# A change to a kernel

A Trainium2 kernel in Tile. Each change is traced through the code before it is run; then its result is given, and at the end why.

## The inputs

From the reference program:

~~~python
D_MODEL = 1024
BATCH = 1
SEQ = 1024
DEPTH = 1
CHUNK = 64
N_BRANCH = 4
BRANCH_W = D_MODEL // N_BRANCH
RMS_EPS = 1e-6
NEG_BIG = -1e30
LOG_FLOOR = 1e-30
HG_HEADS = 4
HG_DK = 128
HG_DV = BRANCH_W // HG_HEADS
POOL_WINDOWS = (2, 4, 8, 16)
POOL_GROUP = BRANCH_W // len(POOL_WINDOWS)
SA_HEADS = 4
SA_DH = BRANCH_W // SA_HEADS
IDX_HEADS = 8
IDX_DH = 64
TOPK_MAX = 256
Q_BLOCK = 128
N_MEM = 256
MEM_HEADS = 4
MEM_DH = BRANCH_W // MEM_HEADS
D_FF = -(-8 * D_MODEL // (3 * 256)) * 256
SPLIT_SIZES = (HG_HEADS * HG_DK, HG_HEADS * HG_DK, BRANCH_W, BRANCH_W,
               BRANCH_W,
               SA_HEADS * SA_DH, SA_DH, SA_DH,
               IDX_HEADS * IDX_DH, IDX_DH, IDX_HEADS,
               MEM_HEADS * MEM_DH)
N_IN = sum(SPLIT_SIZES)
kernel_name = "hybrid_hgrn2_pool_dsa_memxattn_block"
F32 = jnp.float32
_drawn_inputs = setup_inputs
def setup_inputs(seed: int = 0) -> dict:
    key = jax.random.key(seed)
    ks = jax.random.split(key, 18)
    L, D = DEPTH, D_MODEL
    nrm = lambda k, shape, fan: jax.random.normal(k, shape, F32) * (fan ** -0.5)
    gain = lambda k, shape: 1.0 + 0.1 * jax.random.normal(k, shape, F32)
    return {
        "x": jax.random.normal(ks[0], (BATCH, SEQ, D), F32),
        "mem": jax.random.normal(ks[1], (BATCH, N_MEM, D), F32),
        "lb_logits": jax.random.normal(ks[2], (L, HG_HEADS * HG_DK), F32),
        "w_in": nrm(ks[3], (L, D, N_IN), D),
        "w_gate": nrm(ks[4], (L, N_BRANCH, D, D), D),
        "w_branch": nrm(ks[5], (L, N_BRANCH, BRANCH_W, D), BRANCH_W),
        "w_out": nrm(ks[6], (L, D, D), D),
        "hgrn_norm": gain(ks[7], (L, BRANCH_W)),
        "pool_w": nrm(ks[8], (L, len(POOL_WINDOWS), POOL_GROUP, POOL_GROUP), POOL_GROUP),
        "pool_scale": gain(ks[9], (L, BRANCH_W)),
        "w_mem_kv": nrm(ks[10], (L, D, 2 * MEM_HEADS * MEM_DH), D),
        "norm_mem": gain(ks[11], (L, D)),
        "norm_mix_pre": gain(ks[12], (L, D)),
        "norm_mix_post": gain(ks[13], (L, D)),
        "norm_ffn_pre": gain(ks[14], (L, D)),
        "norm_ffn_post": gain(ks[15], (L, D)),
        "w_ffn_gate_up": nrm(ks[16], (L, D, 2 * D_FF), D),
        "w_ffn_down": nrm(ks[17], (L, D_FF, D), D_FF),
    }
def setup_inputs(seed=0):
    import zlib
    import numpy as np
    out = dict(_drawn_inputs(seed))
    spreads = {}
    factors = {'norm_mem': 4.606, 'hgrn_norm': 3.432, 'pool_scale': 2.802}
    for name, (base, spread) in spreads.items():
        noise = np.random.default_rng([zlib.crc32(name.encode()), seed]).standard_normal(out[name].shape)
        drawn = base * np.exp(spread * noise) if base else spread * noise
        out[name] = __import__('jax').numpy.asarray(drawn.astype(out[name].dtype))
    for name, factor in factors.items():
        out[name] = (out[name] * factor).astype(out[name].dtype)
    return out
~~~

## The kernel

This version passes the check below. Parts that the changes do not touch are left out, as marked.

~~~python
from contextlib import ExitStack
import numpy as np
import concourse.bass as bass
import concourse.tile as tile
from concourse import mybir
from concourse.masks import make_identity
from concourse._compat import with_exitstack
F32 = mybir.dt.float32
F32R = mybir.dt.float32r
U8 = mybir.dt.uint8
AF = mybir.ActivationFunctionType
OP = mybir.AluOpType
AX = mybir.AxisListType
D = 1024
T = 1024
HT = 512
NK = D // 128
CH = 64
N_IN = 3016
D_FF = 2816
EPS = 1e-6
NEG = -1e30
POOL_K = (3, 7)
DROPPED = -3e38
C_HQ, C_HF, C_HI, C_HG, C_PZ = 0, 512, 1024, 1280, 1536
C_SQ, C_SK, C_SV, C_IQ, C_IK, C_IW, C_MQ = 1792, 2048, 2112, 2176, 2688, 2752, 2760
BR_A, BR_B, BR_C, BR_M = 0, 1, 2, 3
@with_exitstack
def tile_hybrid_block(ctx, tc, x, x_t, mem_t, cols, w_in, w_gate, w_branch, w_out, hgrn_norm,
# ... lines 30 to 35 left out
    sb = ctx.enter_context(tc.tile_pool(name="sb", bufs=1))
    ps = ctx.enter_context(tc.tile_pool(name="ps", bufs=1, space=bass.MemoryType.PSUM))
    dr = ctx.enter_context(tc.tile_pool(name="dr", bufs=1, space=bass.MemoryType.DRAM))
    CLASSES = {"b16": 5, "b8": 4, "b4": 6, "t2": 3, "pj": 2}
    def st(shape, dt=F32, name=None, bufs=1, tag=None):
        return sb.tile(shape, dt, name=name, tag=tag or name, bufs=CLASSES.get(tag, bufs))
    PSUM_BUFS = {"A": 4, "B": 2, "C": 2}
    def pt(tag):
        return ps.tile([128, 512], F32, name="ps" + tag, tag="ps" + tag, bufs=PSUM_BUFS[tag])
    def f32(ap):
        return ap.bitcast(F32)
    dma = nc.sync.dma_start
    def debug(name, ap):
        if dbg is not None and name in dbg:
            dma(dbg[name], ap)
# ... lines 51 to 53 left out
    def bcast_row(src, n):
        return bass.AP(tensor=src.tensor, offset=src.offset, ap=[[0, 128], [1, n]])
    masks = st([128, 6, 32], U8, name="masks")
    def build_masks():
        for l in range(6):
            m = st([128, 128], name="mtmp", tag="t2")
# ... lines 60 to 71 left out
            for r in range(4):
                rs = slice(32 * r, 32 * r + 32)
                nc.vector.tensor_copy(masks[rs, l, :], m[rs, rs])
    biasc = st([128, 256], name="biasc")
    invc = st([128, 2, 16], name="invc")
    def build_consts():
        nc.gpsimd.memset(biasc, 0.0)
        nc.gpsimd.memset(biasc[0:64, 192:256], NEG)
        for g in range(4):
            w = 2 << g
            r0 = 64 * (g % 2)
            nc.gpsimd.memset(invc[r0:r0 + 64, g // 2, :], 1.0 / w)
            for t in range(w - 1):
                nc.gpsimd.memset(invc[r0:r0 + 64, g // 2, t:t + 1], 1.0 / (t + 1))
        for z in (hstate, zhalo, att, att32):
            nc.gpsimd.memset(z, 0.0)
# ... lines 88 to 92 left out
    poolw = st([128, 2, 2, 128], F32R, name="poolw")
    def load_small():
        dma(hgain, bcast_row(hgrn_norm, 256))
        lg = st([128, 8], name="lg")
# ... lines 97 to 113 left out
    h1d = [dr.tile([128, D], F32, name=f"h1d{i}", tag=f"h1d{i}") for i in range(8)]
    skd = st([128, 2, T], F32R, name="skd", tag="b8")
    ikh = dr.tile([128, 2, HT], F32, name="ikh", tag="ikh")
    mkd = dr.tile([128, 2, 2, 256], F32, name="mkd", tag="mkd")
    vgd = dr.tile([128, 2, 4, 256], F32, name="vgd", tag="vgd")
# ... lines 119 to 125 left out
    att32 = st([128, 4, 32], name="att32")
    def copy(o, i):
        nc.scalar.activation(o, i, AF.Copy)
    def split_ps(p, hi, lo):
        nc.scalar.activation(hi, p, AF.Copy)
        nc.vector.tensor_tensor(lo, p, f32(hi), op=OP.subtract)
    def twice_silu(o, t, p):
        nc.scalar.activation(t, p, AF.Tanh, scale=0.5)
        nc.vector.scalar_tensor_tensor(o, t, 1.0, p, op0=OP.add, op1=OP.mult)
    def pow_half(ms, w=1):
        r = st([128, 8], name="rstd", bufs=6)
        nc.gpsimd.tensor_tensor(r[:, 0:w], ms, mhalf[:, 0:w], op=OP.pow)
        return r
    def rstd_of(ss, n, w=1):
        ms = st([128, 8], name="ms", bufs=6)
        nc.vector.tensor_scalar(ms[:, 0:w], ss, 1.0 / n, EPS, op0=OP.mult, op1=OP.add)
        return pow_half(ms[:, 0:w], w)
    def mean_eps(ss):
        ms = st([128, 1], name="mse", bufs=10)
        nc.vector.tensor_scalar(ms, ss, 1.0 / D, EPS, op0=OP.mult, op1=OP.add)
        return ms
    def rstd_two(ms0, s1):
        ms = st([128, 8], name="ms", bufs=6)
        nc.vector.tensor_scalar(ms[:, 0:1], s1, 1.0 / D, ms0, op0=OP.mult, op1=OP.add)
        return pow_half(ms[:, 0:1])
    def square_sum(src, junk, name="ss"):
        ss = st([128, 1], name=name, bufs=10)
        nc.scalar.activation(junk, src, AF.Square, accum_out=ss)
        return ss
    def norm_gain(dst, src, gain, junk=None):
        ss = square_sum(src, dst if junk is None else junk)
        r = rstd_of(ss, D)
        nc.vector.scalar_tensor_tensor(dst, src, r[:, 0:1], gain, op0=OP.mult, op1=OP.mult)
    def transpose_in(xn, hi, lo, c0, tag):
        for g in range(2):
            p = pt(tag)
            pv = p.rearrange("p (a b) -> p a b", a=4)
            for a in range(4):
                k = 4 * g + a
                nc.tensor.transpose(pv[:, a, :], xn[:, k * 128:(k + 1) * 128], ident)
            split_ps(pv, hi[:, 4 * g:4 * g + 4, c0:c0 + 128], lo[:, 4 * g:4 * g + 4, c0:c0 + 128])
    side = []
    side_tag = ["A"]
    def spt():
        return pt(side_tag[0])
    def step_side():
        for e in list(side):
            for _ in range(e[1]):
                if next(e[0], "end") == "end":
                    side.remove(e)
                    break
    def start(gen, rate=1):
        e = [gen, rate]
        side.append(e)
        return e
    def need(e):
        if e in side:
            for _ in e[0]:
                pass
            side.remove(e)
    class Unit:
        def __init__(self, loads, shape, mm, evac=None, pre=None, proj=None):
            self.loads, self.shape, self.mm, self.evac = loads, shape, mm, evac
            self.pre, self.proj, self.hold, self.pieces = pre, proj, 0, 1
        def load(self):
            a, b = self.shape
            raw = st([128, 1024], name="raw", bufs=3)
            self.raw = raw[:, 0:a * b].rearrange("p (a b) -> p a b", a=a)
            for c0, c1, src in self.loads:
                dma(self.raw[:, :, c0:c1], src)
        def pload(self):
            if self.proj is not None:
                self.praw = st([128, 2, 128], name="praw", bufs=3)
                dma(self.praw, self.proj)
        def split(self):
            a, b = self.shape
            hi = st([128, 1024], F32R, name="wh", bufs=3)
            lo = st([128, 1024], F32R, name="wl", bufs=3)
            self.hi = hi[:, 0:a * b].rearrange("p (a b) -> p a b", a=a)
            self.lo = lo[:, 0:a * b].rearrange("p (a b) -> p a b", a=a)
            n = a // self.pieces
            for k in range(0, a, n):
                r = slice(k, k + n)
                eng = nc.vector if k % (2 * n) else nc.gpsimd
                nc.scalar.activation(self.hi[:, r], self.raw[:, r], AF.Copy)
                eng.tensor_tensor(self.lo[:, r], self.raw[:, r], f32(self.hi[:, r]), op=OP.subtract)
        def psplit(self):
            if self.proj is not None:
                pj = st([128, 2, 2, 128], F32R, name="pjw", tag="pj")
                self.phi, self.plo = pj[:, 0], pj[:, 1]
                nc.scalar.activation(self.phi, self.praw, AF.Copy)
                nc.gpsimd.tensor_tensor(self.plo, self.praw, f32(self.phi), op=OP.subtract)
    def kview(w, k0, nk, c0, n):
        return bass.AP(tensor=w.tensor, offset=w.offset + k0 * 128 * w.shape[1] + c0,
                       ap=[[w.shape[1], 128], [128 * w.shape[1], nk], [1, n]])
    def fm_mm(u, p, xh, xl, n=HT, whi=None, wlo=None, nk=NK, n0=0):
        whi = u.hi if whi is None else whi
        wlo = u.lo if wlo is None else wlo
        ns = slice(n0, n)
        for k in range(nk):
            nc.tensor.matmul(p[:, ns], whi[:, k, :], xh[:, k, ns], start=(k == 0), stop=False)
            nc.tensor.matmul(p[:, ns], whi[:, k, :], xl[:, k, ns], start=False, stop=False)
            nc.tensor.matmul(p[:, ns], wlo[:, k, :], xh[:, k, ns], start=False, stop=(k == nk - 1))
    def fm_unit(w, cols, evac, x_of, n=HT, pre=None, tag="B"):
        loads, o = [], 0
        for c, wd in cols:
            loads.append((o, o + wd, kview(w, 0, NK, c, wd)))
            o += wd
        def mm(u):
            u.p = pt(tag)
            fm_mm(u, u.p, *x_of(), n)
        return Unit(loads, (NK, 128), mm, evac and (lambda u: evac(u.p)), pre=pre)
    def by_token_halves(u0, u1, x_of):
        ev0, ev1 = u0.evac, u1.evac
        def mm0(u):
            u.p = pt("B")
        def mm1(u):
            u.p = pt("B")
            for n0 in (0, 256):
                for v in (u0, u1):
                    fm_mm(v, v.p, *x_of(), n0 + 256, n0=n0)
        u0.mm, u1.mm, u1.hold = mm0, mm1, 1
        u0.evac, u1.evac = None, lambda u: [ev0(u0), ev1(u1)]
    def tm_units(w, ktiles, k0, cols, xT_of, tags, evac, pre=None, defer=0):
        acc, res, waiting = [], [], []
        n = sum(wd for _, wd in cols)
        nu = ktiles // 2
        for ui in range(nu):
            loads, o = [], 0
            for c, wd in cols:
                loads.append((o, o + wd, kview(w, k0 + 2 * ui, 2, c, wd)))
                o += wd
            def mm(u, ui=ui):
                if ui == 0:
                    acc.extend(pt(t) for t in tags)
                xh, xl = xT_of()
                waiting.append((ui, u))
                if nu - defer <= ui < nu - 1:
                    return
                for t in range(4):
                    ts_ = slice(t * 128, (t + 1) * 128)
                    for vi, v in waiting:
                        for a in range(2):
                            k = 2 * vi + a
                            e = k == ktiles - 1
                            nc.tensor.matmul(acc[t][:, 0:n], xh[:, k, ts_], v.hi[:, a, :], start=(k == 0), stop=False)
                            nc.tensor.matmul(acc[t][:, 0:n], xh[:, k, ts_], v.lo[:, a, :], start=False, stop=False)
                            nc.tensor.matmul(acc[t][:, 0:n], xl[:, k, ts_], v.hi[:, a, :], start=False, stop=e)
                    if defer and ui == nu - 1:
                        evac(acc[t], t)
                waiting.clear()
            def end(u):
                for t in range(4):
                    evac(acc[t], t)
            u = Unit(loads, (2, n), mm, end if ui == nu - 1 and not defer else None, pre=pre if ui == 0 else None)
            u.hold = max(0, ui - (nu - defer)) if defer else 0
            res.append(u)
        return res
    prog = []
    def run():
        units = [e for e in prog if isinstance(e, Unit)]
        n = len(units)
        prog[0](lambda j: units[j].load())
        done = [0, 0]
        def advance(i):
            while done[0] < min(n, i + 3):
                units[done[0]].split()
                done[0] += 1
                if done[0] + 2 < n:
                    units[done[0] + 2].load()
            while done[1] < min(n, i + 2):
                units[done[1]].psplit()
                done[1] += 1
                if done[1] + 2 < n:
                    units[done[1] + 2].pload()
        i = 0
        for e in prog[1:]:
            if not isinstance(e, Unit):
                e()
                continue
            if e.pre is not None:
                e.pre()
            advance(i - e.hold)
            e.mm(e)
            step_side()
            if e.evac is not None:
                e.evac(e)
            i += 1
    S = {}
    def mem_front(load):
        mh, ml = S["memT"] = (st([128, NK, 256], F32R, name="memh", tag="b8"),
                              st([128, NK, 256], F32R, name="meml", tag="b8"))
        mt = st([128, NK, 256], name="memx", tag="b8")
        def load_mem(a, b):
            dma(mt[:, a:b], mem_t[a * 128:b * 128, :].rearrange("(k p) t -> p k t", p=128))
        dma(colt, cols)
        S["xts"] = [load_xt(0, k) for k in range(0, NK, 2)]
        load_mem(0, 4)
        load(0)
        load_mem(4, 8)
        load(1)
        load(2)
        nc.vector.memset(ones, 1.0)
        nc.vector.memset(mhalf, -0.5)
        make_identity(nc, ident)
        S["u0gen"] = uT_gen0()
        next(S["u0gen"])
        for k in range(NK):
            g = g_mem[:, k:k + 1]
            nc.scalar.activation(mh[:, k], mt[:, k], AF.Identity, scale=g)
            nc.vector.scalar_tensor_tensor(ml[:, k], mt[:, k], g, f32(mh[:, k]), op0=OP.mult, op1=OP.subtract)
        S["mt"] = mt
    def mem_rstd():
        mt = S["mt"]
        nc.scalar.activation(mt, mt, AF.Square)
        for w in (4, 2, 1):
            nc.vector.tensor_tensor(mt[:, 0:w], mt[:, 0:w], mt[:, w:2 * w], op=OP.add)
        S["mrstd"] = st([128, 256], name="mrstd", tag="t2")
        copy(S["mrstd"], rstd_rows(mt[:, 0], "C")[:, 0:256])
    def rstd_rows(acc, tag):
        n = acc.shape[-1] // 128
        p = pt(tag)
        for t in range(n):
            nc.tensor.matmul(p[:, t:t + 1], acc[:, t * 128:(t + 1) * 128], ones[:, 0:1], start=True, stop=True)
        return to_rows(rstd_of(p[:, 0:n], D, n), n, pt(tag))
    def to_rows(rs, n, p):
        for t in range(n):
            nc.tensor.matmul(p[:, t * 128:(t + 1) * 128], rs[:, t:t + 1].to_broadcast([128, 128]), ident,
                             start=True, stop=True)
        return p
    def ev_mk(c):
        def f(p):
            if c == 0:
                S["mkt"] = st([128, 2, 2, 256], F32R, name="mkt", tag="b4")
            mk = st([128, 256], name="mk", tag="t2")
            nc.vector.tensor_tensor(mk, p[:, 0:256], S["mrstd"], op=OP.mult)
            split_ps(mk, S["mkt"][:, c, 0, :], S["mkt"][:, c, 1, :])
            if c == 1:
                dma(mkd, f32(S["mkt"]))
        return f
    def ev_mv(c):
        def f(p):
            mvT = st([128, 256], name="mvT", tag="t2")
            nc.vector.tensor_tensor(mvT, p[:, 0:256], S["mrstd"], op=OP.mult)
            q = pt("C")
            for t in range(2):
                nc.tensor.transpose(q[:, t * 128:(t + 1) * 128], mvT[:, t * 128:(t + 1) * 128], ident)
            copy(mvt[:, :, c * 128:(c + 1) * 128], q[:, 0:256].rearrange("p (a b) -> p a b", a=2))
        return f
    def load_x(i):
        xt = st([128, D], name="xt", tag="b4")
        dma(xt, x[i * 128:(i + 1) * 128, :])
        return xt
    def load_xt(h, k):
        xt = st([128, 2, HT], name="xt2", tag="b4")
        dma(xt, x_t[k * 128:(k + 2) * 128, h * HT:(h + 1) * HT].rearrange("(k p) t -> p k t", p=128))
        return xt
    def uT_alloc():
        S["uT"] = (st([128, NK, HT], F32R, name="uTh", tag="b16"), st([128, NK, HT], F32R, name="uTl", tag="b16"))
    def uT_pair(xt, k, r):
        hi, lo = S["uT"]
        for a in range(2):
            u = xt[:, a]
            nc.vector.scalar_tensor_tensor(u, u, g_pre[:, k + a:k + a + 1], r, op0=OP.mult, op1=OP.mult)
            copy(hi[:, k + a], u)
            eng = nc.gpsimd if k + a in POOL_K else nc.vector
            eng.tensor_tensor(lo[:, k + a], u, f32(hi[:, k + a]), op=OP.subtract)
    def uT_gen0():
        uT_alloc()
        part = []
        for k in range(4):
            sq = st([128, 2, HT], name="xsq", tag="b4")
            acc = st([128, HT], name="xss", tag="t2")
            nc.scalar.activation(sq, S["xts"][k], AF.Square)
            eng = nc.gpsimd if k < 2 else nc.vector
            eng.tensor_tensor(acc, sq[:, 0], sq[:, 1], op=OP.add)
            part.append(acc)
            if k % 2:
                eng.tensor_tensor(part[k - 1], part[k - 1], acc, op=OP.add)
        nc.vector.tensor_tensor(part[0], part[0], part[2], op=OP.add)
        yield
        r = rstd_rows(part[0], "C")
        yield
        for k in range(0, NK, 2):
            uT_pair(S["xts"][k // 2], k, r)
            if k % 4:
                yield
    def rows1():
        rs = st([128, 4], name="xrs")
        for t in range(4):
            xt = load_x(4 + t)
            r = rstd_of(square_sum(xt, xt), D)
            nc.vector.tensor_copy(rs[:, t:t + 1], r[:, 0:1])
        yield
        copy(rrow, to_rows(rs, 4, spt()))
    def uT_gen1():
        uT_alloc()
        xts = [load_xt(1, 0)]
        for k in range(0, NK, 2):
            if k + 2 < NK:
                xts.append(load_xt(1, k + 2))
            uT_pair(xts[k // 2], k, rrow)
            yield
    def ikd_alloc(h):
        S["ikd"] = st([128, 2, T], F32R, name="ikd", tag="b8")
        if h == 1:
            dma(f32(S["ikd"][:, :, 0:HT]), ikh)
    def ev_skik(h):
        def f(p):
            ikd = S["ikd"]
            c = slice(h * HT, (h + 1) * HT)
            copy(skd[0:64, 0, c], p[0:64])
            copy(ikd[64:128, 0, c], p[64:128])
            nc.vector.tensor_tensor(skd[0:64, 1, c], p[0:64], f32(skd[0:64, 0, c]), op=OP.subtract)
            nc.vector.tensor_tensor(ikd[64:128, 1, c], p[64:128], f32(ikd[64:128, 0, c]), op=OP.subtract)
            dma(f32(skd[64:128, :, c]), f32(skd[0:64, :, c]))
            dma(f32(ikd[0:64, :, c]), f32(ikd[64:128, :, c]))
            if h == 0:
                dma(ikh, f32(ikd[:, :, 0:HT]))
        return f
    def stack_evac(p):
        q = st([128, 2, HT], F32R, name="qst", tag="b4")
        lo = st([128, HT], F32R, name="qlo", tag="t2")
        copy(q[0:64, 0, :], p[0:64])
        copy(q[64:128, 1, :], p[64:128])
        nc.vector.tensor_tensor(lo[0:64], p[0:64], f32(q[0:64, 0, :]), op=OP.subtract)
        nc.vector.tensor_tensor(lo[64:128], p[64:128], f32(q[64:128, 1, :]), op=OP.subtract)
        dma(f32(q[64:128, 0, :]), f32(lo[0:64]))
        dma(f32(q[0:64, 1, :]), f32(lo[64:128]))
        return q
    def ev_iq(h, c):
        def f(p):
            if c == 0:
                score_alloc(h)
            need(S.get(("score", h, c - 2)))
            for g in S.get(("memgen", h), []) if h == 0 else []:
                need(g)
            q = stack_evac(p)
            S["score", h, c] = start(score_gen(h, c, q), 1)
        return f
    def ev_sq(h, c):
        def f(p):
            S["sq", h, c] = stack_evac(p)
        return f
    def score_alloc(h):
        if h == 0:
            t = st([128, 896], name="sc0", tag="b4")
            S["sc", 2], S["sc", 3] = t[:, 0:384], t[:, 384:896]
        else:
            S["sc", 4] = st([128, 768], name="sc4", tag="pj")[:, 0:640]
            S["sc", 5] = st([128, 768], name="sc5", tag="pj")
            t = st([128, 1920], name="sc6", tag="b8")
            S["sc", 6], S["sc", 7] = t[:, 0:896], t[:, 896:1920]
    def score_gen(h, c, q):
        ikd = S["ikd"]
        yield
        for i in ((2, 3) if h == 0 else (4, 5, 6, 7)):
            L = (i + 1) * 128
            sc = S["sc", i]
            tc0 = (i % 4) * 128
            for o in range(0, L, 512):
                n = min(512, L - o)
                for a in range(2):
                    p = spt()
                    nc.tensor.matmul(p[:, 0:n], q[:, a, tc0:tc0 + 128], ikd[:, 0, o:o + n], start=True, stop=False)
                    nc.tensor.matmul(p[:, 0:n], q[:, a, tc0:tc0 + 128], ikd[:, 1, o:o + n], start=False, stop=True)
                    r = st([128, HT], name="relu", tag="t2")
                    nc.scalar.activation(r[:, 0:n], p[:, 0:n], AF.Relu)
                    w = iwt[:, i, 2 * c + a:2 * c + a + 1]
                    if c == 0 and a == 0:
                        nc.vector.tensor_scalar(sc[:, o:o + n], r[:, 0:n], w, None, op0=OP.mult)
                    else:
                        nc.vector.scalar_tensor_tensor(sc[:, o:o + n], r[:, 0:n], w, sc[:, o:o + n],
                                                       op0=OP.mult, op1=OP.add)
            if c == 3:
                nc.vector.memset(sc[0:64, L - 64:L], NEG)
            yield
    def topk_gen(h, budget):
        while any(("score", h, c) not in S or S["score", h, c] in side for c in range(4)):
            yield
        spent = 0.0
        for i in ((2, 3) if h == 0 else (4, 5, 6, 7)):
            sc = S["sc", i]
            L = (i + 1) * 128
            debug(f"sc{i}", sc)
            for r in range(32):
                m8 = st([128, 8], name="m8", bufs=3)
                nc.vector.max(m8, sc)
                nc.vector.match_replace(sc, m8, sc, DROPPED)
                spent += 2 * (L * 1.04e-3 + 0.07)
                if spent > budget:
                    spent -= budget
                    yield
            nc.vector.tensor_scalar(sc, sc, 0.66 * DROPPED, NEG, op0=OP.is_gt, op1=OP.mult)
            S["bias", i] = sc
    def yT_out(on, y, t):
        p = spt()
        for c in range(2):
            nc.tensor.transpose(p[:, c * 128:(c + 1) * 128], on[:, c * 128:(c + 1) * 128], ident)
        pv = p[:, 0:256].rearrange("p (a b) -> p a b", a=2)
        split_ps(pv, y[:, 0, :, t * 128:(t + 1) * 128], y[:, 1, :, t * 128:(t + 1) * 128])
    def dsa_gen(h):
        y = S["yc", h] = st([128, 2, 2, HT], F32R, name="yc", tag="b8")
        for t in range(4):
            i = 4 * h + t
            L = (i + 1) * 128
            if i >= 2:
                while ("bias", i) not in S:
                    yield
            bias = biasc[:, 256 - L:256] if i < 2 else S["bias", i]
            onacc = st([128, 4, 64], name="on", bufs=2)
            nh = 2 if L <= 512 else 1
            for h0 in range(0, 4, nh):
                P = st([128, nh, T // nh], name="P", tag="b4")
                mx = st([128, 4], name="mx", bufs=3)
                sm = st([128, 2], name="sm", bufs=3)
                for j in range(nh):
                    hd = h0 + j
                    q = S["sq", h, hd // 2][:, hd % 2, t * 128:(t + 1) * 128]
                    npc = 0
                    for o in range(0, L, 512):
                        n = min(512, L - o)
                        p = spt()
                        nc.tensor.matmul(p[:, 0:n], q, skd[:, 0, o:o + n], start=True, stop=False)
# ... lines 550 to 560 left out
                PT = st([128, 8, 128], name="PT", tag="b4")
                todo = [(j, b) for j in range(nh) for b in range(i + 1)]
                for g in range(0, len(todo), 4):
                    m = min(4, len(todo) - g)
                    p = spt()
                    for a in range(m):
                        j, b = todo[g + a]
                        nc.tensor.transpose(p[:, a * 128:(a + 1) * 128], P[:, j, b * 128:(b + 1) * 128], ident)
                    copy(PT[:, g:g + m, :], p[:, 0:m * 128].rearrange("p (a b) -> p a b", a=m))
                yield
                po = spt()
# ... lines 572 to 583 left out
    def ev_mq(h, c):
        def f(p):
            q = st([128, 2, HT], F32R, name="mqs", tag="b4")
            split_ps(p, q[:, 0, :], q[:, 1, :])
            S["mq", h, c] = q
            if c == 1:
                S["memgen", h] = [start(mem_gen(h, (0, 2)), 1), start(mem_gen(h, (1, 3), 1), 1)]
        return f
    def mem_gen(h, tiles, lag=0):
# ... lines 593 to 596 left out
        for t in tiles:
            tt = slice(t * 128, (t + 1) * 128)
            P = st([128, 4, 256], name="P", tag="b4")
            sums = st([128, 4], name="sums", bufs=3)
            mx = st([128, 8], name="mmx", bufs=2)
            for a in range(2):
# ... lines 603 to 605 left out
                for c in range(2):
                    q = S["mq", h, c]
                    nc.tensor.matmul(pv[:, c, :], q[r, 0, tt], mkt[r, c, 0, :], start=True, stop=False)
                    nc.tensor.matmul(pv[:, c, :], q[r, 0, tt], mkt[r, c, 1, :], start=False, stop=False)
# ... lines 610 to 617 left out
            PT = st([128, 8, 128], name="PT", tag="b4")
            for g in range(2):
                p = spt()
                for a in range(4):
                    hd, nb = 2 * g + a // 2, a % 2
                    nc.tensor.transpose(p[:, a * 128:(a + 1) * 128], P[:, hd, nb * 128:(nb + 1) * 128], ident)
                copy(PT[:, 4 * g:4 * g + 4, :], p.rearrange("p (a b) -> p a b", a=4))
            yield
            po = spt()
# ... lines 627 to 640 left out
        def f(p, t):
            if t == 0:
                if h == 0:
                    S["vg"] = st([128, 2, 4, 256], name="vg", tag="b8")
                    S["hg"] = S["vg"][:, 1]
                else:
                    S["hg"] = st([128, 4, 256], name="hgx", tag="b4")
            hg = S["hg"]
            sg = st([128, 256], name="hsg", tag="t2")
            twice_silu(sg, sg, p[:, 0:256])
            nc.vector.scalar_tensor_tensor(hg[:, t, :], sg, 0.5, hgain, op0=OP.mult, op1=OP.mult)
            nc.vector.tensor_scalar(iwt[:, 4 * h + t, :], p[:, 256:264], 8 ** -0.5, 0.125, op0=OP.mult, op1=OP.mult)
            if h == 1 and t == 3:
                dma(vgd[:, 1], hg)
        return f
    def ev_hi(h):
        def f(p, t):
            if t == 0:
                S["hi"] = S["vg"][:, 0] if h == 0 else st([128, 4, 256], name="hix", tag="b4")
            copy(S["hi"][:, t, :], p[:, 0:256])
            nc.vector.tensor_copy(svt[:, 4 * h + t, :], p[:, 256:320])
            if t == 3:
                if h == 1:
                    dma(vgd[:, 0], S["hi"])
                else:
                    S["v_ready", 0] = True
        return f
    def vg_reload():
        S["vg"] = st([128, 2, 4, 256], name="vg", tag="b8")
        dma(S["vg"], vgd)
        S["v_ready", 1] = True
    def ev_hf(h, hd):
        def f(p):
            need(S.get(("hgrn", h, hd - 1)))
            k, sg, fb = S["hw"][:, 0, :], S["hw"][:, 4, :], S["hw"][:, 5, :]
            nc.scalar.activation(sg, p, AF.Sigmoid)
            lb, om = lbt[:, hd, 0:1], lbt[:, hd, 1:2]
            nc.vector.tensor_scalar(k, sg, -1.0, 1.0, op0=OP.mult, op1=OP.add)
            nc.vector.tensor_scalar(k, k, om, 0.5, op0=OP.mult, op1=OP.mult)
            nc.vector.tensor_scalar(sg, sg, om, lb, op0=OP.mult, op1=OP.add)
            big = 2.0 ** 40
            nc.vector.tensor_scalar(fb, sg, big, float(np.float32(1e-30)) * big, op0=OP.mult, op1=OP.max)
            nc.vector.tensor_scalar(fb, fb, 1.0, None, op0=OP.min)
            nc.vector.tensor_scalar(sg, sg, 1.0 / big, None, op0=OP.max)
            S["hf"] = (sg, fb)
        return f
    def ev_hq(h, hd):
        def f(p):
            q, sg = S["hw"][:, 1, :], S["hw"][:, 6, :]
            twice_silu(q, sg, p)
            S["hgrn", h, hd] = start(hgrn_gen(h, hd, *S["hf"]), 1)
        return f
    def c4(ap):
        return ap.rearrange("p (a b) -> p a b", a=4)
    def hgrn_gen(h, hd, fa, fb):
# ... lines 696 to 705 left out
        def levels(ls):
            def views(i, l):
                w = 2 << l
                return [a.rearrange("p (n w) -> p n w", w=w) for a in (b, hw[:, 4 + i, :], k, q)]
            for i, l in enumerate(ls):
                H = 1 << l
# ... lines 712 to 717 left out
            for i, l in enumerate(ls):
                H = 1 << l
# ... lines 720 to 723 left out
        def gram32(todo):
            p = spt()
            pv = p.rearrange("p (l c t) -> p l c t", l=4, c=4)
            for j, (l, a, c) in enumerate(todo):
                for i in range(16):
                    s = slice(i * 32, i * 32 + 32)
                    r = 32 * (i % 4)
                    nc.tensor.matmul(pv[r:r + 32, j, i // 4, :], a[:, s], c[:, s], start=True, stop=True,
                                     tile_position=(0, r))
            for j, (l, a, c) in enumerate(todo):
                nc.vector.copy_predicated(att32, masks[:, l, None, :].to_broadcast([128, 4, 32]), pv[:, j])
        X = levels((0, 1, 2))
        yield
        gram32([(l, X[l], X[l]) for l in (0, 1, 2)] + [(5, k, q)])
        X = levels((3, 4, 5))
        yield
        gram32([(l, X[l - 3], X[l - 3]) for l in (3, 4)])
        for r in range(4):
            rs = slice(32 * r, 32 * r + 32)
            nc.vector.tensor_copy(att[rs, :, rs], att32[rs])
        p = spt()
        pv = c4(p[:, 0:128])
# ... lines 746 to 751 left out
        X = levels((6,))[0]
# ... lines 753 to 769 left out
        for c in range(4):
            nc.tensor.transpose(p[:, c * 128:(c + 1) * 128], k[:, c * 128:(c + 1) * 128], ident)
        copy(kT, p)
        yield
        while ("v_ready", h) not in S:
# ... lines 775 to 797 left out
        nc.vector.tensor_reduce(ss, sq, axis=AX.X, op=OP.add)
        r = rstd_of(ss, 64, 4)
        ov = c4(og)[:, :, 64 * (hd % 2):64 * (hd % 2) + 64]
        nc.vector.tensor_tensor(ov, pv, r[:, 0:4, None].to_broadcast([128, 4, 64]), op=OP.mult)
# ... lines 802 to 813 left out
    def ev_pz(h, c):
        def f(p):
            z = st([128, 528], name="pz", tag="b4")
            nc.gpsimd.tensor_copy(z[:, 0:16], zhalo[:, c, :])
            copy(z[:, 16:528], p)
            nc.gpsimd.tensor_copy(zhalo[:, c, :], z[:, 512:528])
            S["pool", h, c] = start(pool_gen(h, c, z), 1)
        return f
    def pool_gen(h, c, z):
# ... lines 823 to 826 left out
        def add(o, i, sh, lo, r0=0):
            nc.vector.tensor_tensor(o[r0:128, lo:528], i[r0:128, lo:528], i[r0:128, lo - sh:528 - sh], op=OP.add)
# ... lines 829 to 847 left out
        hl = st([128, 2, HT], F32R, name="phl", tag="b4")
        copy(hl[:, 0, :], z[:, 16:528])
        nc.vector.tensor_tensor(hl[:, 1, :], z[:, 16:528], f32(hl[:, 0, :]), op=OP.subtract)
        yield
# ... lines 852 to 856 left out
        nc.vector.tensor_scalar(ys, p, pscale[:, c:c + 1], None, op0=OP.mult)
        copy(y[:, 0, c, :], ys)
        nc.vector.tensor_tensor(y[:, 1, c, :], ys, f32(y[:, 0, c, :]), op=OP.subtract)
        if c == 1:
            debug(f"yb{h}", f32(y).rearrange("p a b c -> p (a b c)"))
    def gate_units(h, br, ykey, fs, first=False, last=False, pre=None):
        res = []
        for f in fs:
            def mm(u):
                u.p, u.q = pt("B"), pt("C")
                fm_mm(u, u.p, *S["uT"])
                y = S[ykey, h]
                fm_mm(u, u.q, y[:, 0], y[:, 1], whi=u.phi, wlo=u.plo, nk=2)
# ... lines 870 to 890 left out
    def stag(tag):
        def f():
            side_tag[0] = tag
        return f
    def wout_units(h):
        res = []
        for ch in range(2):
            def evac(p, t, ch=ch):
                cs = slice(ch * 512, (ch + 1) * 512)
                if ch == 0 and t == 0:
                    side_tag[0] = "A"
                    S["wo"] = st([128, 4, D], name="wo", tag="b16")
                    g = S["gains"] = st([128, 2, D], name="gains", tag="b8")
                    dma(g[:, 0, :], bcast_row(norm_mix_post, D))
                    dma(g[:, 1, :], bcast_row(norm_ffn_pre, D))
                ss = square_sum(p, st([128, HT], name="wjunk", tag="t2"), name="wss")
                S["wss", t, ch] = ss if ch else mean_eps(ss)
                nc.vector.tensor_tensor(S["wo"][:, t, cs], p, S["gains"][:, 0, cs], op=OP.mult)
                if ch == 1:
                    h1_tile(h, t)
            res += tm_units(w_out, NK, 0, [(ch * 512, 512)], lambda: S["mT"], "BBCC" if ch else "AAAA", evac,
                            pre=stag("A" if ch else "C"), defer=2 * ch)
        return res
    def h1_tile(h, t):
        if t == 0:
            S["h1x"] = {0: load_x(4 * h)}
        if t < 3:
            S["h1x"][t + 1] = load_x(4 * h + t + 1)
        wo = S["wo"][:, t, :]
        r = rstd_two(S["wss", t, 0], S["wss", t, 1])
        un = S["un", t] = st([128, D], name="un", tag="b4")
        nc.vector.scalar_tensor_tensor(wo, wo, r[:, 0:1], S["h1x"][t], op0=OP.mult, op1=OP.add)
        dma(h1d[4 * h + t], wo)
        norm_gain(un, wo, S["gains"][:, 1, :])
    def u2_gen(h, tag):
        S["u2T"] = (st([128, NK, HT], F32R, name="u2h", tag="b16"), st([128, NK, HT], F32R, name="u2l", tag="b16"))
        for t in range(4):
            transpose_in(S["un", t], S["u2T"][0], S["u2T"][1], t * 128, tag)
            yield
    def ffn_units(h, groups, late):
        res = []
        f0 = 0
        for gi, n in enumerate(groups):
            last = gi == len(groups) - 1
            def ev_g(j, fp):
                def f(p):
                    if fp == 0 and j == 0:
                        S["hT"] = (st([128, 8, HT], F32R, name="hTh", tag="b16"),
                                   st([128, 8, HT], F32R, name="hTl", tag="b16"))
                    sg = S["silu", j] = st([128, HT], name="silu", tag="t2")
                    twice_silu(sg, sg, p)
                return f
            def ev_u(j, fp):
                def f(p):
                    sg = S["silu", j]
                    nc.vector.scalar_tensor_tensor(sg, sg, 0.5, p, op0=OP.mult, op1=OP.mult)
                    hh, hl = S["hT"][0][:, fp + j, :], S["hT"][1][:, fp + j, :]
                    copy(hh, sg)
                    nc.gpsimd.tensor_tensor(hl, sg, f32(hh), op=OP.subtract)
                return f
            for fp in range(n):
                c = (f0 + fp) * 128
                res.append(fm_unit(w_fgu, [(c, 128)], ev_g(0, fp), lambda: S["u2T"]))
                res.append(fm_unit(w_fgu, [(D_FF + c, 128)], ev_u(0, fp), lambda: S["u2T"]))
                if h == 1 and gi == 0 and fp == 0:
                    by_token_halves(res[0], res[1], lambda: S["u2T"])
            if last:
                res.append(late)
            for ch in range(2):
                def evac(p, t, ch=ch, gi=gi, last=last):
                    side_tag[0] = "A"
                    if gi == 0 and ch == 0 and t == 0:
                        S["acc"] = st([128, 4, D], name="acc", tag="b16")
                    cs = slice(ch * 512, (ch + 1) * 512)
                    o = S["acc"][:, t, cs]
                    if gi == 0:
                        copy(o, p)
                    else:
                        nc.vector.tensor_tensor(o, p, o, op=OP.add)
                    if last:
                        if ch == 0 and t == 0:
                            S["fgain"] = st([128, D], name="fgain", tag="b4")
                            dma(S["fgain"], bcast_row(norm_ffn_post, D))
                        ss = square_sum(o, st([128, HT], name="wjunk", tag="t2"), name="wss")
                        S["fss", t, ch] = ss if ch else mean_eps(ss)
                        if ch == 0:
                            nc.vector.tensor_tensor(o, o, S["fgain"][:, cs], op=OP.mult)
                        else:
                            g = st([128, HT], name="og", tag="t2")
                            nc.vector.tensor_tensor(g, o, S["fgain"][:, cs], op=OP.mult)
                            final_tile(h, t, g)
                res += tm_units(w_fd, n, f0, [(ch * 512, 512)], lambda: S["hT"], "BBCC" if ch else "AAAA", evac,
                                pre=stag("A" if ch else "C"), defer=3 if last and ch == 1 and h == 1 else 0)
            f0 += n
        return res
    def final_tile(h, t, g):
        i = 4 * h + t
        if t == 0:
            S["fh"] = {}
        for j in range(t, min(t + 2, 4)):
            if j not in S["fh"]:
                S["fh"][j] = st([128, D], name="ht", tag="b4")
                dma(S["fh"][j], h1d[4 * h + j])
        a = S["acc"][:, t, :]
        r = rstd_two(S["fss", t, 0], S["fss", t, 1])
        for c in range(2):
            cs = slice(c * 512, (c + 1) * 512)
            nc.vector.scalar_tensor_tensor(a[:, cs], g if c else a[:, cs], r[:, 0:1], S["fh"][t][:, cs], op0=OP.mult, op1=OP.add)
            dma(out[i * 128:(i + 1) * 128, cs], a[:, cs])
    def all_of(gen):
        for _ in gen:
            pass
    def XT():
        return S["uT"]
    def wu(c, evac, pre=None):
        return fm_unit(w_in, [(c, 128)], evac, XT, pre=pre)
    def skik(h):
        return fm_unit(w_in, [(C_SK, 64), (C_IK, 64)], ev_skik(h), XT)
    def head(h, hd):
        return [wu(C_HF + 128 * hd, ev_hf(h, hd)), wu(C_HQ + 128 * hd, ev_hq(h, hd))]
    def thg(h):
        return tm_units(w_in, NK, 0, [(C_HG, 256), (C_IW, 8)], XT, "AAAA", ev_hg(h), pre=stag("C")) + [stag("A")]
    def thi(h):
        return tm_units(w_in, NK, 0, [(C_HI, 256), (C_SV, 64)], XT, "AAAA", ev_hi(h), pre=stag("C")) + [stag("A")]
    def iq(h):
        return [wu(C_IQ + 128 * c, ev_iq(h, c)) for c in range(4)]
    def two(c0, ev, h):
        return [wu(c0 + 128 * c, ev(h, c)) for c in range(2)]
    def mix_alloc(h):
        ymb = st([128, 2, 2, 2, HT], F32R, name="ymb", tag="b16")
        S["ym", h], S["yb", h] = ymb[:, 0], ymb[:, 1]
        S["hw"] = st([128, 8, HT], name="hw", tag="b16")
    def needs(*keys):
        def f():
            for k in keys:
                e = S[k]
                for g in (e if isinstance(e[0], list) else [e]):
                    need(g)
        return f
    def begin0(load):
        mem_front(load)
        S["u0"] = start(S["u0gen"], 1)
    prog.append(begin0)
    kv_units = [fm_unit(w_mem_kv, [(c * 128, 128)], None, lambda: S["memT"], n=256, tag="A") for c in range(4)]
    for i, u in enumerate(kv_units):
        u.pieces = 1 if i else 4
    def kv_out():
        mem_rstd()
        for c in range(4):
            (ev_mk(c) if c < 2 else ev_mv(c - 2))(kv_units[c].p)
    prog += kv_units + [lambda: need(S["u0"]), load_small, build_consts, build_masks]
    prog.append(lambda: [mix_alloc(0), ikd_alloc(0)])
    mq = two(C_MQ, ev_mq, 0)
    prog += [mq[0], kv_out, mq[1]] + [lambda: start(rows1())] + thg(0) + [skik(0)] + head(0, 0) + iq(0)
    def go_topk(h, budget):
        def f():
            S["topk", h] = start(topk_gen(h, budget), 1)
        return f
    def go_dsa(h, rate):
        def f():
            S["dsa", h] = start(dsa_gen(h), rate)
        return f
    prog += [go_topk(0, 2.2)] + two(C_PZ, ev_pz, 0) + thi(0)
    prog += two(C_SQ, ev_sq, 0) + [go_dsa(0, 1)] + head(0, 1)
    prog += [needs(("memgen", 0))] + gate_units(0, BR_M, "ym", range(8), first=True)
    prog += head(0, 2) + [needs(("pool", 0, 0), ("pool", 0, 1))] + gate_units(0, BR_B, "yb", range(8))
    prog += head(0, 3) + [needs(("topk", 0), ("dsa", 0))] + gate_units(0, BR_C, "yc", range(8))
    prog += [needs(*(("hgrn", 0, i) for i in range(4)))] + gate_units(0, BR_A, "ya", range(8), last=True)
    def start_u1():
        S["u1"] = start(uT_gen1(), 1)
    prog += [start_u1] + wout_units(0)
    def front1():
        need(S["u1"])
        ikd_alloc(1)
        S["u2", 0] = start(u2_gen(0, "C"), 1)
    prog += [front1] + thg(1) + [needs(("u2", 0))] + [skik(1)] + iq(1) + [go_topk(1, 4.2)] + thi(1) + two(C_SQ, ev_sq, 1)
    def late0():
        S["u1b"] = start(uT_gen1(), 1)
    prog += [go_dsa(1, 1)] + ffn_units(0, (8, 8, 6), late0)
    def rest1():
        need(S["u1b"])
        need(S["topk", 1])
        need(S["dsa", 1])
        mix_alloc(1)
        vg_reload()
        S["mkt"] = st([128, 2, 2, 256], F32R, name="mkt", tag="b4")
        dma(f32(S["mkt"]), mkd)
    prog += [rest1] + head(1, 0) + two(C_MQ, ev_mq, 1) + gate_units(1, BR_C, "yc", range(5), first=True)
    prog += head(1, 1) + gate_units(1, BR_C, "yc", range(5, 8), first=True) + two(C_PZ, ev_pz, 1)
    prog += [needs(("memgen", 1))] + gate_units(1, BR_M, "ym", range(2)) + head(1, 2)
    prog += gate_units(1, BR_M, "ym", range(2, 8)) + [needs(("pool", 1, 0), ("pool", 1, 1))] + gate_units(1, BR_B, "yb", range(1))
    prog += head(1, 3) + gate_units(1, BR_B, "yb", range(1, 8))
    prog += [needs(*(("hgrn", 1, i) for i in range(4)))] + gate_units(1, BR_A, "ya", range(8), last=True)
    prog += wout_units(1)
    prog += [lambda: all_of(u2_gen(1, "A"))] + ffn_units(1, (8, 8, 6), lambda: None)
    run()
_INS = ['x', 'x_t', 'mem_t', 'cols', 'w_in', 'w_gate', 'w_branch', 'w_out', 'hgrn_norm', 'pool_w', 'w_mem_kv',
        'norm_mix_post', 'norm_ffn_pre', 'norm_ffn_post', 'w_ffn_gate_up', 'w_ffn_down']
_OUTS = [((1, 1024, 1024), 'float32')]
def lay_out(inputs):
    a = {k: np.asarray(v) for k, v in inputs.items()}
    a["x_t"], a["mem_t"] = a["x"][0].T, a["mem"][0].T
    a["cols"] = np.concatenate([a[k][0].reshape(-1, 128).T
                                for k in ("norm_mem", "norm_mix_pre", "pool_scale", "lb_logits")], axis=1)
    return {k: np.ascontiguousarray(a[k]) for k in _INS}
def kernel(**inputs):
    import concourse.bacc as _bacc
    from concourse.bass_utils import run_bass_kernel_spmd as _run
    nc = _bacc.Bacc("TRN2", target_bir_lowering=False, num_devices=1)
    arrays, args = {}, []
    for name, a in lay_out(inputs).items():
        arrays[f"in_{name}_dram"] = a
        args.append(nc.dram_tensor(f"in_{name}_dram", a.shape, mybir.dt.from_np(a.dtype), kind="ExternalInput").ap())
    for i, (shape, dtype) in enumerate(_OUTS):
        dt = mybir.dt.from_np(np.dtype(dtype))
        args.append(nc.dram_tensor(f"out_{i}_dram", shape, dt, kind="ExternalOutput").ap())
    with tile.TileContext(nc) as tc:
        tile_hybrid_block(tc, *args)
    r = _run(nc, [arrays], core_ids=[0])
    return r.results[0]["out_0_dram"]
~~~

## The check

Each version is built for the chip and then run in the instruction-level simulator with its race detector on. The run must end, and the outputs must be finite and agree with the reference within bounds. A version can fail by a data race, a semaphore race, a deadlock, NaN or inf, wrong values, a read of memory that it has not written, or a refusal by the build. The simulator fills memory that was never written with NaN and refuses most reads of bytes that still belong to an earlier tile. Tile gives a tile its slot at its first write; tiles of one tag take their slots in the order in which the code first writes them, while other ready work may be reordered; a deadlock over slots is found when the kernel is built. The race detector takes semaphore waits and drains, with what follows from them, as order. Queue order serves between TensorE's matmuls and transposes, except in the row-tile case below; on another engine it does not order a compute instruction's write after an earlier compute instruction's read, whatever the distance. It also counts as data races, when nothing orders them, two engines on one PSUM bank and 32-partition quadrant, reads included; two matmuls from different row tiles of one tiling mode into one bank and quadrant; and two Pool instructions in which different Q7 cores both read or both write the same 16 partitions, the cores being counted from each operand's start partition. A wait on an engine's compute instruction covers its earlier compute instructions. Most reads of SBUF or PSUM bytes last written under another tensor's name are refused, padding included.

## Change 1, to the kernel above

~~~diff
--- before.py
+++ after.py
@@ -330,6 +330,7 @@
         make_identity(nc, ident)
         S["u0gen"] = uT_gen0()
         next(S["u0gen"])
+        next(S["u0gen"])
         for k in range(NK):
             g = g_mem[:, k:k + 1]
             nc.scalar.activation(mh[:, k], mt[:, k], AF.Identity, scale=g)
@@ -341,13 +342,13 @@
         for w in (4, 2, 1):
             nc.vector.tensor_tensor(mt[:, 0:w], mt[:, 0:w], mt[:, w:2 * w], op=OP.add)
         S["mrstd"] = st([128, 256], name="mrstd", tag="t2")
-        copy(S["mrstd"], rstd_rows(mt[:, 0], "C")[:, 0:256])
-    def rstd_rows(acc, tag):
+        copy(S["mrstd"], to_rows(rstd_cols(mt[:, 0], "C"), 2, pt("C"))[:, 0:256])
+    def rstd_cols(acc, tag):
         n = acc.shape[-1] // 128
         p = pt(tag)
         for t in range(n):
             nc.tensor.matmul(p[:, t:t + 1], acc[:, t * 128:(t + 1) * 128], ones[:, 0:1], start=True, stop=True)
-        return to_rows(rstd_of(p[:, 0:n], D, n), n, pt(tag))
+        return rstd_of(p[:, 0:n], D, n)
     def to_rows(rs, n, p):
         for t in range(n):
             nc.tensor.matmul(p[:, t * 128:(t + 1) * 128], rs[:, t:t + 1].to_broadcast([128, 128]), ident,
@@ -404,8 +405,9 @@
                 eng.tensor_tensor(part[k - 1], part[k - 1], acc, op=OP.add)
         nc.vector.tensor_tensor(part[0], part[0], part[2], op=OP.add)
         yield
-        r = rstd_rows(part[0], "C")
-        yield
+        rs = rstd_cols(part[0], "C")
+        yield
+        r = to_rows(rs, 4, pt("C"))
         for k in range(0, NK, 2):
             uT_pair(S["xts"][k // 2], k, r)
             if k % 4:
@@ -1033,15 +1035,15 @@
     prog.append(begin0)
     kv_units = [fm_unit(w_mem_kv, [(c * 128, 128)], None, lambda: S["memT"], n=256, tag="A") for c in range(4)]
     for i, u in enumerate(kv_units):
-        u.pieces = 1 if i else 4
+        u.pieces = 2 if i else 4
     def kv_out():
         mem_rstd()
         for c in range(4):
             (ev_mk(c) if c < 2 else ev_mv(c - 2))(kv_units[c].p)
-    prog += kv_units + [lambda: need(S["u0"]), load_small, build_consts, build_masks]
+    prog += kv_units + [lambda: need(S["u0"])]
     prog.append(lambda: [mix_alloc(0), ikd_alloc(0)])
     mq = two(C_MQ, ev_mq, 0)
-    prog += [mq[0], kv_out, mq[1]] + [lambda: start(rows1())] + thg(0) + [skik(0)] + head(0, 0) + iq(0)
+    prog += [mq[0], kv_out, mq[1]] + [lambda: start(rows1())] + thg(0) + [load_small, build_consts, build_masks, skik(0)] + head(0, 0) + iq(0)
     def go_topk(h, budget):
         def f():
             S["topk", h] = start(topk_gen(h, budget), 1)
~~~

### Trace

1. Hunks in order.
   - `mem_front`: a second `next(S["u0gen"])`, before the `mh`/`ml` loop. It touches PSUM tag "C", tags "ms" and "rstd", and `ones`, `mhalf`.
   - `mem_rstd` and the helper: `rstd_rows` becomes `rstd_cols`, which returns the SBUF `rstd` tile. The caller now does `to_rows(..., 2, pt("C"))`.
   - `uT_gen0`: `rs = rstd_cols(...)`, yield, then `r = to_rows(rs, 4, pt("C"))`.
   - `kv_units`: `pieces` goes from 1 to 2 for units 1 to 3.
   - `prog`: `load_small, build_consts, build_masks` leave the place after `need(S["u0"])` and go after `thg(0)`, before `skik(0)`.

2. Second `next`. The first `next` runs `uT_gen0` to its first yield, with `part[0]` complete. The second runs `rstd_cols(part[0], "C")`: n = 512 // 128 = 4, so four matmuls write columns 0 to 3 of one "C" bank, with `ones[:, 0:1]` as moving operand. Are `ones` and `mhalf` written by then? `nc.vector.memset(ones, 1.0)` and `nc.vector.memset(mhalf, -0.5)` stand above the first `next`, and `make_identity(nc, ident)` precedes it too. Those writers come first in code order, so the dependencies are tracked.

3. `rstd_of(p[:, 0:n], D, n)`: VectorE reads PSUM into `ms[:, 0:4]`; GpSimd then does `pow` from `ms` and `mhalf`, both SBUF. GpSimd touches no PSUM. The result is `r`, [128, 8], and `to_rows` reads `rs[:, t:t + 1]` for t = 0..3, all within the four written columns.

4. Does `rs` survive across the yield? Tag "rstd" has 6 slots. Between the second `next` and the resumption in `step_side` of the first kv unit, the code runs the `mh`/`ml` loop, `advance` and `fm_mm`. None calls `pow_half`. Its slot is not needed by another tile, and Tile's release would follow the transposing matmuls in any case.

5. "C" has 2 slots. The column tile takes one and is last read by `tensor_scalar` in `rstd_of`; `r` takes the other and lives through the `uT_pair` calls. The order of first writes is the same as before: column tile, then row tile. kv units use "A" (4 units, 4 slots, held until `kv_out`), so they do not compete with "C". `need(S["u0"])` drains the generator before `kv_out` asks for "C" again. No cycle.

6. `mem_rstd`: Python evaluates `rstd_cols(mt[:, 0], "C")` before `pt("C")`, giving the old order. mt[:, 0] is 256 wide, so n = 2, matching the literal 2; `to_rows` writes columns 0 to 255, and `[:, 0:256]` reads just those. `uT_gen0` uses 4 for 512 columns, all written before `uT_pair` reads `r`. The name `rstd_rows` has no printed caller left.

7. `pieces = 2`: `split` has a = 8, n = 4. k = 0: 0 % 8 = 0, GpSimd, slice 0:4. k = 4: 4 % 8 = 4, VectorE, slice 4:8. Both halves of `hi` and `lo` are covered once, all in SBUF. The two engines write disjoint bytes, and each subtraction reads the `hi` half that ScalarE wrote just before it. Coverage is complete.

8. Moved builders: what is read between the old place and the new one? The span is `mix_alloc`, `ikd_alloc`, `mq[0]`, `kv_out`, `mq[1]`, `rows1`, `thg(0)`.
   - `mq` and `kv_out` read `mrstd`, `ident`, `mvt`, `mkt`: none is written by the moved functions in the printed lines.
   - `rows1` reads x, `mhalf`, `ident` and writes `rrow`.
   - `mem_gen` runs here as a side generator; its hidden lines are not guessed at.
   - `thg(0)` ends in `ev_hg(0)`.

9. `ev_hg` contains `nc.vector.scalar_tensor_tensor(hg[:, t, :], sg, 0.5, hgain, op0=OP.mult, op1=OP.mult)`. Who writes `hgain`? `dma(hgain, bcast_row(hgrn_norm, 256))` in `load_small`. No other printed line writes it. In the old order `load_small` ran before `mq[0]`, well ahead.

10. When does the evacuation run? `tm_units` with ktiles = 8 gives nu = 4 units; `defer` is 0, so unit 3 has `end` as `evac`. Trip ui = 0 allocates four "A" banks; ui = 1 and 2 accumulate; at ui = 3 `run` calls `e.mm(e)`, `step_side()`, then `e.evac(e)`, which calls `evac(acc[t], t)` for t = 0..3. Next in `prog` is `stag("A")`, and only then `load_small`. So all four reads of `hgain` are traced before its only printed write.

11. Could Tile put the DMA first? Tile derives dependencies from the traced access order. A read traced ahead of the write becomes at most write-after-read: the DMA waits for VectorE, which worsens nothing but fixes nothing. At the read, `hgain` has had no write, so no data of its own and, by the rule that the first write gives a slot, no slot of its own yet. Whichever stage catches it, the fault is a read of never-written memory. If the simulator executes it, the bytes are NaN filler and would flow into `hg`; the read itself comes first.

12. Might hidden lines write `hgain`? Lines 88 to 92 lie before `load_small`, in the area of declarations, and cannot be read; the explicit load in `load_small` is the printed writer and supplies the gain. The finding rests on it.

13. Remaining moved items. `lbt` (presumably from `lg`) is first read in `ev_hf(0, 0)`, in `head(0, 0)`, after the new place. `masks`, `att`, `att32`, `hstate` serve `hgrn_gen`, started by `ev_hq` later. `zhalo` is read in `ev_pz`, `poolw` and `invc` in pooling, `biasc` in `dsa_gen`, all later. `iwt` is written by `ev_hg` itself. Only `hgain` is crossed. `mtmp` takes "t2" slots, whose earlier tiles here are short-lived; `mrstd` is finished in `kv_out`.

14. Weighing: the PSUM handling, the split generator step and the piece count hold. The moved `load_small` makes four VectorE reads of `hgain` precede its load on every schedule. The forecast is a failure by reading memory that was not yet written; the less likely alternatives are the build rejecting that read first, or its being reported as NaN.

Verdict before the run: it reads memory that it has not written, or goes out of bounds (chance of passing: 3 in 100).

### Result

The version read memory that it had not written, or went out of bounds.

~~~text
RuntimeError: Attempt to read data for sbuf tensor hgain_71 (id: 14) accessed memory that's uninitialized
~~~

## Trying a fix

Step 9 found this fault, and steps 10 and 11 fix its order: `hgain_71` in the message is the `hgain` tile, uninitialized when `ev_hg(0)` reads it. The repair must trace `load_small` before `thg(0)`; `build_consts` and `build_masks` can stay after it.

~~~diff
--- before.py
+++ after.py
@@ -1044,5 +1044,5 @@
     prog.append(lambda: [mix_alloc(0), ikd_alloc(0)])
     mq = two(C_MQ, ev_mq, 0)
-    prog += [mq[0], kv_out, mq[1]] + [lambda: start(rows1())] + thg(0) + [load_small, build_consts, build_masks, skik(0)] + head(0, 0) + iq(0)
+    prog += [mq[0], kv_out, mq[1]] + [lambda: start(rows1()), load_small] + thg(0) + [build_consts, build_masks, skik(0)] + head(0, 0) + iq(0)
     def go_topk(h, budget):
         def f():
~~~

The load of `hgain` is now traced before all four reads in `ev_hg(0)`, so each read waits for the DMA. `load_small` still follows `mq[1]`, and the two builders still follow `thg(0)`, ahead of their printed readers. The remaining risk lies in left-out lines: staging tiles of `load_small`, a builder's result read in `mem_gen`, or a slot conflict of `mtmp` in "t2". No such reader or long-held tile is printed, so a pass is likely. Chance of passing: 88 in 100.

The patched version passed the check.

The run confirms that tracing `load_small` before `thg(0)` removes the refusal and that no second fault was behind it; the patched version was not run on a chip. This cures the fault with no extra order. It gives up deferring `load_small` past `thg(0)`. The try's "must" is too strict: a separate entry with only the `hgain` DMA before `thg(0)` would also put the write before the reads, with the rest of `load_small` left later. The late builders passed only together with the other hunks.

## Why change 1 failed

The rule that decides the case is that Tile's dependencies follow the traced order, so a tile's write must be traced before its first read. In straight-line code that Tile orders, a write traced later can only be made to wait for that read and never supplies its data. Before the change, the place of `load_small` ahead of `mq[0]` protected these reads. On a chip `hg` of the first half would be computed with whatever those SBUF bytes held in place of the gain, so it would be harmed too (not run).

The trace in hindsight. Steps 9 and 10 decided it and hold.

Step 8 is false where it counts `mvt` among the tiles that `mq` and `kv_out` read: in the printed lines `ev_mv` writes `mvt` through `copy(mvt[...], ...)`. `mrstd` and `mkt` are read there only after `kv_out` itself has written them. The conclusion of the step does not depend on it.

The result settles step 14's alternatives: the build accepted the read, and the simulator refused it before any NaN was reported. Step 12's doubt about lines 88 to 92 also closes, as no hidden write came first. Step 13's `lbt` "presumably from `lg`" is a guess over left-out lines. The patched version keeps the hunks of steps 2 to 7 and the late `build_consts` and `build_masks`, and its pass supports them together, not one by one.

To carry over. When a setup function is moved later in an ordered list of work, list every tile it writes and find the first traced read of each one, including reads in side generators and in callbacks run at the end of the units now ahead of it.
